# A change to a kernel

A Trainium2 kernel in raw Bass. Each change is traced through the code before it is run; then its result is given, and at the end why.

## The inputs

From the reference program:

~~~python
D_MODEL = 1024
BATCH = 1
SEQ = 2048
DEPTH = 1
DEC_BATCH = 8
DEC_SEQ = 4
PAST_LEN = 16384
PAGE_SIZE = 128
M_HEADS = 4
M_QK_DIM = 64
M_V_DIM = 128
M_WIDTH = M_HEADS * M_V_DIM
M_CHUNK = 128
FORGET_BIAS = 3.0
A_HEADS = 8
A_KV_HEADS = 2
A_GROUP = A_HEADS // A_KV_HEADS
A_HEAD_DIM = 64
A_WIDTH = A_HEADS * A_HEAD_DIM
WINDOW = 128
ROPE_THETA = 10000.0
D_FF = 2816
CONV_W = 3
EPS = 1e-6
SPLIT_SIZES = (M_HEADS * M_QK_DIM, M_HEADS * M_QK_DIM, M_WIDTH, M_WIDTH, M_HEADS, M_HEADS,
               A_WIDTH, A_KV_HEADS * A_HEAD_DIM, A_KV_HEADS * A_HEAD_DIM, 2 * D_MODEL)
D_IN_PROJ = sum(SPLIT_SIZES)
kernel_name = "hybrid_mlstm_swa_convffn_step"
F32 = jnp.float32
_drawn_inputs = setup_inputs
def setup_inputs(seed: int = 0) -> dict:
    key = jax.random.key(seed)
    ks = jax.random.split(key, 24)
    nrm = jax.random.normal
    D = D_MODEL
    return {
        "x_prompt": nrm(ks[0], (BATCH, SEQ, D), F32),
        "x_sample": nrm(ks[1], (DEC_BATCH, DEC_SEQ, D), F32),
        "state_mlstm_C": 0.5 * nrm(ks[2], (DEPTH, DEC_BATCH, M_HEADS, M_QK_DIM, M_V_DIM), F32),
        "state_mlstm_n": 0.5 * nrm(ks[3], (DEPTH, DEC_BATCH, M_HEADS, M_QK_DIM), F32),
        "state_mlstm_m": nrm(ks[4], (DEPTH, DEC_BATCH, M_HEADS), F32),
        "cache_swa_k": nrm(ks[5], (DEPTH, DEC_BATCH, WINDOW, A_KV_HEADS, A_HEAD_DIM), F32),
        "cache_swa_v": nrm(ks[6], (DEPTH, DEC_BATCH, WINDOW, A_KV_HEADS, A_HEAD_DIM), F32),
        "state_ffn_conv": nrm(ks[7], (DEPTH, DEC_BATCH, CONV_W - 1, 2 * D_FF), F32),
        "g_mix": 1.0 + 0.05 * nrm(ks[8], (DEPTH, D), F32),
        "w_in": nrm(ks[9], (DEPTH, D, D_IN_PROJ), F32) * D ** -0.5,
        "b_igate": 0.1 * nrm(ks[10], (DEPTH, M_HEADS), F32),
        "b_fgate": FORGET_BIAS + 0.5 * nrm(ks[11], (DEPTH, M_HEADS), F32),
        "g_mhead": 1.0 + 0.05 * nrm(ks[12], (DEPTH, M_HEADS, M_V_DIM), F32),
        "a_sinks": 0.5 * nrm(ks[13], (DEPTH, A_KV_HEADS, A_GROUP), F32),
        "w_a": nrm(ks[14], (DEPTH, M_WIDTH, D), F32) * M_WIDTH ** -0.5,
        "w_b": nrm(ks[15], (DEPTH, A_WIDTH, D), F32) * A_WIDTH ** -0.5,
        "w_out": nrm(ks[16], (DEPTH, D, D), F32) * D ** -0.5,
        "g_ffn": 1.0 + 0.05 * nrm(ks[17], (DEPTH, D), F32),
        "w_up": nrm(ks[18], (DEPTH, D, 2 * D_FF), F32) * D ** -0.5,
        "w_conv": nrm(ks[19], (DEPTH, CONV_W, 2 * D_FF), F32) * CONV_W ** -0.5,
        "b_conv": 0.02 * nrm(ks[20], (DEPTH, 2 * D_FF), F32),
        "w_down": nrm(ks[21], (DEPTH, D_FF, D), F32) * D_FF ** -0.5,
        "g_final": 1.0 + 0.05 * nrm(ks[22], (D,), F32),
    }
def setup_inputs(seed=0):
    import zlib
    import numpy as np
    out = dict(_drawn_inputs(seed))
    spreads = {}
    factors = {'g_mhead': 3.567, 'a_sinks': 122.508, 'b_conv': 3.761}
    for name, (base, spread) in spreads.items():
        noise = np.random.default_rng([zlib.crc32(name.encode()), seed]).standard_normal(out[name].shape)
        drawn = base * np.exp(spread * noise) if base else spread * noise
        out[name] = __import__('jax').numpy.asarray(drawn.astype(out[name].dtype))
    for name, factor in factors.items():
        out[name] = (out[name] * factor).astype(out[name].dtype)
    return out
~~~

## The kernel

This version passes the check below. Parts that the changes do not touch are left out, as marked.

~~~python
from contextlib import ExitStack
import concourse.bass as bass
from concourse import mybir
F32 = mybir.dt.float32
F32R = mybir.dt.float32r
ALU = mybir.AluOpType
ACT = mybir.ActivationFunctionType
AX = mybir.AxisListType
P = 128
D = 1024
KT = D // P
SEQ = 2048
CHUNKS = SEQ // P
SEQS, STEPS = 8, 4
SAMP = SEQS * STEPS
MH, DK, DV = 4, 64, 128
DA = DV + 1
AH, KVH, HD = 8, 2, 64
AG = AH // KVH
WIN = 128
# ... lines 21 to 23 left out
SCALE = 0.125
NEG = -1e30
C_QK, C_MV, C_MO, C_AQ, C_AK, C_AV, C_IF, C_END = 0, 512, 1024, 1536, 2048, 2176, 2304, 2312
PROJ = [(C_QK, 512), (C_MV, 512), (C_MO, 512), (C_AQ, 512), (C_AK, 264)]
def constants():
# ... lines 29 to 33 left out
    parts = {}
# ... lines 35 to 38 left out
    parts["mask"] = np.where(causal, 0.0, NEG)
    parts["mask_s"] = np.where(causal & same, 0.0, NEG)
# ... lines 41 to 47 stand in the diff
    own = (blk[None, 0:SAMP] == row[:, None]) & ((i % STEPS)[None, 0:SAMP] <= step[:, None])
    parts["samp"] = np.concatenate([np.where(i[None, :] >= step[:, None], 0.0, NEG), np.where(own, 0.0, NEG)], 1)
# ... lines 50 to 56 left out
    return at, np.concatenate([np.asarray(v, np.float32) for v in parts.values()], 1)
CAT, _C = constants()
ROWS = [(0, C_QK, 512), (512, C_MV, 512), (1024, C_AQ, 512), (1536, C_AK, 264)]
# ... lines 60 to 62 left out
    def wait(engine, name, count):
        if not (isinstance(count, int) and count <= 0):
            engine.wait_ge(ev(name), count)
    xns, prs = scratch["normed"], scratch["rows"]
    N = CHUNKS + 1
    NP = len(ROWS)
    ident, ones = sb("a_ident", [P, P]), sb("a_ones", [P, P])
    gmix = sb("a_gmix", [P, KT])
    half = sb("a_half", [P, 1])
# ... lines 72 to 257 left out
SPANS = 5
TB = (SEQ + SAMP) // SPANS
MO = 4
SGN = MO + 2 * KT
GUNITS = SPANS * SGN
GRAWS, GWS = 3, 3
SLOTS = (1, 2, 1, 1, 1, 2, 1, 2)
EARLY, LATE = 6, 6
# ... lines 266 to 285 stand in the diff
    small_b = sb("small_b", [P, 8])
    sink = sb("sink", [P, AH])
    sinkr, sinkj = sb("sinkr", [P, KVH]), sb("sinkj", [P, KVH, AG])
    half = sb("half", [P, 4])
    rope = [sb(f"rope{i}", [P, 2, HD]) for i in range(2)]
    qk = [sb(f"qk{i}", [P, 512]) for i in range(2)]
    va = [sb(f"va{i}", [P, MH, DA]) for i in range(2)]
    ar = [sb(f"ar{i}", [P, 776]) for i in range(2)]
    aq = [sb(f"aq{i}", [P, AG, KVH, HD]) for i in range(2)]
    ak = [sb(f"ak{i}", [P, KVH, HD]) for i in range(2)]
# ... lines 296 to 298 left out
    ball, acall = sb("ball", [P, N, 4]), sb("acall", [P, N, 4])
    bm = sb("bm", [P, 8])
    adiag = sb("adiag", [P, MH, P])
    am = sb("am", [P, MH, P])
    rm, nmx = sb("rm", [P, 4]), sb("nmx", [P, 4])
    m0 = sb("m0", [P, 4])
    ex, exo = sb("ex", [P, 8]), sb("exo", [P, 8])
    isc = sb("isc", [P, 4])
    wx, wxo = sb("wx", [P, 8]), sb("wxo", [P, 8])
# ... lines 308 to 313 left out
    kw = sb("kw", [P, MH, DK])
# ... lines 315 to 319 left out
    ktr = sb("ktr", [P, 2, P])
    var = sb("var", [P, 2, KVH, HD])
# ... lines 322 to 324 left out
    smx, snm, sk, ske, sum_, sden, srd = ([sb(f"{t}{i}", [P, 4]) for i in range(2)] for t in ("smx", "snm", "sk", "ske", "sum", "sden", "srd"))
    ht = [sb(f"ht{i}", [P, 8, P]) for i in range(2)]
    kc = sb("kc", [P, SEQS, P])
    vc = sb("vc", [P, SEQS, KVH, HD])
    kct = sb("kct", [P, SEQS, P])
    cs = sb("cs", [P, 2, SEQS, DA])
# ... lines 331 to 335 left out
    wl = [sb(f"gwl{i}", [P, KT * P], F32R) for i in range(GWS)]
    xs = sb("gxs", [P, KT * TB])
# ... lines 338 to 348 stand in the diff
    p45 = pb("p45", [P, 2, 512])
    p67 = pb("p67", [P, 2, 512])
    P_LAST, P_KT, P_PV = p2[:, 8:16], p2[:, 32:160], p2[:, 256:512]
# ... lines 352 to 354 left out
    def bc(ap, shape):
        return ap.to_broadcast(shape)
# ... lines 357 to 362 stand in the diff
    def _(sp):
        def rows_load(n):
            if n > N:
                return
# ... lines 367 to 381 stand in the diff
        def unit_load(u):
            if u >= GUNITS:
# ... lines 384 to 386 left out
            dst = raw[u % GRAWS][:]
# ... lines 388 to 408 left out
        sp.dma_start(cst[:], a["consts"]).then_inc(ev("cst_in"), 16)
# ... lines 410 to 469 stand in the diff
        sp.wait_ge(ev("hh_out1"), 16 * (CHUNKS // 2))
    def unit_act(act, u):
        wait(act, "gmm", u + 1)
        wait(act, f"sg_out{u % 2}", 16 * (u // 2))
        act.activation(sgo[u % 2][:], pp[:, u % 2, 0:TB], ACT.Copy).then_inc(ev("g_read"), 1)
# ... lines 475 to 499 left out
    def units_act(act, n, k):
        for u, h in PLACES[n][k]:
            if h == 1:
                unit_act(act, u)
                unit_high(act, u + GWS)
    def units_dve(dve, n, k):
        for u, h in PLACES[n][k]:
            if h == 0:
                unit_x(dve, u)
                unit_low(dve, u + GWS - 1)
# ... lines 510 to 546 left out
    def rotate(dve, n, q):
# ... lines 548 to 554 left out
        dve.tensor_tensor(s[:, :, 0:H2], r[:, :, H2:HD], bc(sin[:, :, 0:H2], [P, 10, H2]), ALU.mult)
        dve.tensor_tensor(s[:, :, H2:HD], r[:, :, 0:H2], bc(sin[:, :, H2:HD], [P, 10, H2]), ALU.mult).then_inc(ev("rot_done"), 1)
# ... lines 557 to 562 stand in the diff
        for g in range(KVH):
            half_of = lambda t: t[:, 256 * g:256 * g + 256].rearrange("p (j d) -> p j d", j=AG)
            ins = pool.tensor_tensor(aq[q][:, :, g, :], half_of(rc), half_of(rs), ALU.add)
        ins.then_inc(ev("aq_ready"), 1)
    def mix_pe_tr(pe, n, q):
        rows_ready(pe, n)
        wait(pe, "aq_ready", n)
        wait(pe, "pt_ready", 2 * n - 2)
        for j in range(AG):
            mm = pe.transpose(p45[:, 1, j * P:j * P + P], aq[q][:, j].rearrange("p a b -> p (a b)"), K("ident"))
        mm.then_inc(ev("aq_tr"), 1)
# ... lines 574 to 579 stand in the diff
        mm.then_inc(ev("qk_tr"), 1)
    def mix_pe_a(pe, n, q):
        wait(pe, "adiag_ready", n)
        wait(pe, "hmt_ready", n - 1)
        pe.matmul(p3[:], K("ones"), adiag[:].rearrange("p h s -> p (h s)"), start=True, stop=True
# ... lines 585 to 591 stand in the diff
                           qkt[r:r + DK, 2 + h // 2, :], start=True, stop=True)
        mm.then_inc(ev("s_done"), 1)
    def mix_pe_last(pe, n, q, last="last"):
        wait(pe, "mx_ready", n)
        wait(pe, "kt_ready", n)
        wait(pe, "hat_ready", 2 * n - 2)
        pe.matmul(P_LAST, K(last), bm[:], start=True, stop=True).then_inc(ev("last_done"), 1)
    def mix_pe_scores(pe, n, q, i):
# ... lines 600 to 605 left out
        for jj in range(2):
            for g in range(KVH):
                r = HD * g
                mm = pe.matmul(p45[:, g, jj * 256:jj * 256 + 256], aqt[r:r + HD, 2 * i + jj, :],
                               ktr[r:r + HD, :, :].rearrange("p a b -> p (a b)"), start=True, stop=True)
# ... lines 611 to 617 stand in the diff
                           start=True, stop=True)
        mm.then_inc(ev("inter_done"), 1)
    def mix_pe_str(pe, n, q):
        wait(pe, "sb_ready", n)
        wait(pe, "am_ready", n)
        for h in range(MH):
            mm = pe.transpose(p3[:, h * P:h * P + P], sbuf[:, h, :], K("ident"))
        mm.then_inc(ev("s_tr"), 1)
    def mix_pe_intra(pe, n, q):
        wait(pe, "st_ready", n)
        wait(pe, "inr_ready", n)
        for h in range(MH):
            mm = pe.matmul(p67[:, h % 2, DA * (h // 2):DA * (h // 2) + DA], st[:, h, :], va[q][:, h, :],
                           start=True, stop=True)
        mm.then_inc(ev("intra_done"), 1)
# ... lines 633 to 662 left out
    def mix_pe_hm(pe, n, q):
        wait(pe, "hm_ready", n)
        wait(pe, "st_ready", n)
        for h in range(MH):
            mm = pe.transpose(p3[:, h * P:h * P + P], hm[:, h, :], K("ident"))
        mm.then_inc(ev("hm_tr"), 1)
    def mix_dve_a(dve, n, q):
# ... lines 670 to 677 stand in the diff
        wait(dve, "dx_ready", n - 1)
# ... lines 679 to 681 left out
        dve.tensor_reduce(rm[:], am[:], AX.X, ALU.max).then_inc(ev("rm_ready"), 1)
# ... lines 683 to 692 left out
    def mix_dve_s(dve, n, q):
        wait(dve, "s_done", n)
        wait(dve, "dx_ready", n)
        wait(dve, "s_tr", n - 1)
        for e in range(2):
            ins = dve.scalar_tensor_tensor(sbuf[:, e::2, :], p67[:, e, 0:256].rearrange("p (h s) -> p h s", h=2), SCALE,
                                           dx[:, e::2, :], ALU.mult, ALU.mult)
        ins.then_inc(ev("sb_ready"), 1)
    def mix_dve_last(dve, n, q):
# ... lines 702 to 708 stand in the diff
        wait(dve, "mxl_ready", n)
        dve.tensor_tensor(m0[:], m0[:], P_LAST[:, 0:4], ALU.add).then_inc(ev("m_ready"), 1)
# ... lines 711 to 717 stand in the diff
        dve.tensor_reduce(smx[i][:], sm[i][:], AX.X, ALU.max).then_inc(ev("smx1_ready"), 1)
        wait(dve, "smx1_ready", 2 * n - 1 + i)
        dve.tensor_tensor(pair(smx[i][:]), pair(smx[i][:]), sinks(i), ALU.max).then_inc(ev("smx2_ready"), 1)
        wait(dve, "smx2_ready", 2 * n - 1 + i)
        wait(dve, "p_ready", 2 * n - 3 + i)
        dve.tensor_scalar(snm[i][:], smx[i][:], -1.0, None, ALU.mult)
        dve.tensor_tensor(pair(sk[i][:]), sinks(i), pair(smx[i][:]), ALU.subtract).then_inc(ev("sk_ready"), 1)
    def mix_dve_pn(dve, n, q, i):
        wait(dve, "p_ready", 2 * n - 1 + i)
        dve.tensor_tensor(sden[i][:], ske[i][:], sum_[i][:], ALU.add).then_inc(ev("sden_ready"), 1)
# ... lines 728 to 730 left out
        dve.tensor_tensor(sm[i][:], sm[i][:], bc(srd[i][:, :, None], [P, AG, 256]), ALU.mult).then_inc(ev("pn_ready"), 1)
    def mix_dve_inter(dve, n, q):
        wait(dve, "inter_done", n)
        wait(dve, "isc_ready", n)
        wait(dve, "nu_ready", n - 1)
        for e in range(2):
            ins = dve.tensor_tensor(inr[:, e::2, :], p67[:, e, 0:2 * DA].rearrange("p (h s) -> p h s", h=2),
                                    bc(isc[:, e::2, None], [P, 2, DA]), ALU.mult)
        ins.then_inc(ev("inr_ready"), 1)
    def mix_dve_isc(dve, n, q):
        wait(dve, "exo_ready", n)
        dve.tensor_scalar(isc[:], exo[:, 0:4], SCALE, None, ALU.mult).then_inc(ev("isc_ready"), 1)
# ... lines 743 to 759 left out
    def mix_dve_h2(dve, n, q):
        wait(dve, "hq_ready", n)
        dve.tensor_reduce(hv[:], hq[:], AX.X, ALU.add).then_inc(ev("hv1_ready"), 1)
        wait(dve, "hv1_ready", n)
        dve.tensor_scalar(hv[:], hv[:], 1.0 / DV, EPS, ALU.mult, ALU.add).then_inc(ev("hv2_ready"), 1)
    def mix_dve_h3(dve, n, q):
        wait(dve, "hr_ready", n)
# ... lines 767 to 775 stand in the diff
        ins.then_inc(ev("c_ready"), 1)
    def mix_act_tr(act, n, q):
        wait(act, "aq_tr", n)
        wait(act, "sc_done", 2 * n - 2)
# ... lines 780 to 785 left out
    def mix_act_dx(act, n, q):
        wait(act, "ex_ready", n)
        wait(act, "sb_ready", n - 1)
        for h in range(MH):
            ins = act.activation(dx[:, h, :], am[:, h, :], ACT.Exp, bias=nmx[:, h:h + 1])
# ... lines 791 to 794 left out
    def mix_act_w(act, n, q):
        wait(act, "wx_ready", n)
# ... lines 797 to 803 stand in the diff
        wait(act, "sk_ready", 2 * n - 1 + i)
        wait(act, "sden_ready", 2 * n - 3 + i)
        act.activation(ske[i][:], sk[i][:], ACT.Exp)
        for x in range(AG):
            ins = act.activation(sm[i][:, x, :], sm[i][:, x, :], ACT.Exp, bias=snm[i][:, x:x + 1],
# ... lines 809 to 814 left out
    def mix_act_st(act, n, q):
        wait(act, "s_tr", n)
        wait(act, "intra_done", n - 1)
        act.activation(st[:], p3[:].rearrange("p (a b) -> p a b", a=4), ACT.Copy).then_inc(ev("st_ready"), 1)
    def mix_act_hm(act, n, q):
        wait(act, "hm_tr", n)
        hh_stored(act, n - 2, q)
        act.activation(ht[q][:, 0:4, :], p3[:].rearrange("p (a b) -> p a b", a=4), ACT.Copy).then_inc(ev("hmt_ready"), 1)
    def mix_act_ha(act, n, q, i):
        wait(act, "pv_done", 2 * n - 1 + i)
        hh_stored(act, n - 2, q)
        act.activation(blocks(ht[q])[:, :, i, :], P_PV.rearrange("p (g t) -> p g t", g=KVH), ACT.Copy
                       ).then_inc(ev("hat_ready"), 1)
    def mix_pool_v(pool, n, q):
        rows_ready(pool, n)
        wait(pool, "pv_done", 2 * n - 2)
# ... lines 831 to 837 stand in the diff
        wait(pool, "hn_ready", n)
        wait(pool, "hv1_ready", n - 1)
        pool.tensor_tensor(hq[:], hn[:], hn[:], ALU.mult).then_inc(ev("hq_ready"), 1)
    def mix_pool_h2(pool, n, q):
        wait(pool, "hv2_ready", n)
        wait(pool, "hm_ready", n - 1)
# ... lines 844 to 851 stand in the diff
    def samp_act_kc(act):
# ... lines 853 to 860 stand in the diff
            src = aqt[:, j, 0:SAMP].rearrange("p (b t) -> p b t", b=SEQS)
            dve.tensor_copy(aqp[:].rearrange("p (b j t) -> p b j t", b=SEQS, j=AG)[:, :, j], src)
            ins = dve.tensor_copy(adg.rearrange("p b (j t) -> p b j t", j=AG)[:, :, j], src)
        ins.then_inc(ev("aqz_ready"), 1)
# ... lines 865 to 871 stand in the diff
        for b in range(SEQS):
            for g in range(KVH):
# ... lines 874 to 926 stand in the diff
            own = ptn[0:SAMP, 256 + P * g:256 + P * g + P].rearrange("p (b i j t) -> p b i j t", b=SEQS, i=2, j=2)
# ... lines 928 to 930 left out
            for b in range(SEQS):
                for jj in range(2):
                    mm = pe.matmul(P_PV[HD * jj:HD * jj + HD, 64 * g + 8 * b:64 * g + 8 * b + 8], vc[:, b, g, :], t[:, b, :, jj, :],
# ... lines 934 to 948 stand in the diff
            for b in range(SEQS):
                for e in range(2):
                    r, c0 = DK * e, DA * j
                    mm = pe.matmul(p67[0:SAMP, e, c0:c0 + DA], qbz[r:r + DK, j, SAMP * b:SAMP * b + SAMP], cs[r:r + DK, j, b, :],
# ... lines 953 to 981 stand in the diff
        dve.wait_ge(ev("decs_done"), 1)
        dve.tensor_copy(decs[:], p2[:, 32:32 + 2 * SEQS]).then_inc(ev("decs_ready"), 1)
    def samp_dve_c(dve):
        dve.wait_ge(ev("decs_ready"), 1)
        for b in range(SEQS):
            dve.wait_ge(ev("cup_s"), b + 1)
            for j in range(2):
                ins = dve.scalar_tensor_tensor(cs[:, j, b, :], cs[:, j, b, :], decs[:, SEQS * j + b:SEQS * j + b + 1],
                                               p67[:, b % 2, DA * j:DA * j + DA], ALU.mult, ALU.add)
            ins.then_inc(ev("cs_ready"), 1)
    @block.tensor
    def _(pe):
        units_pe(pe, 0, 0)
# ... lines 995 to 1002 stand in the diff
            mix_pe_a(pe, n, q)
# ... lines 1004 to 1017 left out
            units_pe(pe, n, 5)
# ... lines 1019 to 1067 stand in the diff
            units_dve(dve, n, 0)
            mix_dve_sm(dve, n, q, 1)
# ... lines 1070 to 1075 left out
            units_dve(dve, n, 2)
            mix_dve_pn(dve, n, q, 1)
# ... lines 1078 to 1115 stand in the diff
        for u in range(GWS):
# ... lines 1117 to 1124 stand in the diff
            mix_act_dx(act, n, q)
            units_act(act, n, 1)
# ... lines 1127 to 1134 left out
            mix_act_pt(act, n, q, 1)
            units_act(act, n, 5)
# ... lines 1137 to 1179 stand in the diff
T = PT + BS * STEPS
GT, GROUPS = 6, 3
LAST = FT - GT * GROUPS
SPANS = 5
TB = (SEQ + SAMP) // SPANS
# ... lines 1185 to 1191 left out
MO = 4
SGN = MO + 2 * KT
# ... lines 1194 to 1204 left out
    units = [("branch", 0, i) for i in range(KT)] + [("out", 0, i) for i in range(KT)]
# ... lines 1206 to 1238 left out
    def wait(engine, name, count):
        if not (isinstance(count, int) and count <= 0):
            engine.wait_ge(ev(name), count)
    hhs, sgs = scratch["mixed"], scratch["gates"]
# ... lines 1243 to 1714 left out
def build(nc, a):
    scratch = {
        "normed": nc.dram_tensor("xn_rows", [P, KT, (CHUNKS + 1) * P], F32).ap(),
        "rows": nc.dram_tensor("proj_rows", [CHUNKS + 1, P, WROW], F32).ap(),
        "mixed": nc.dram_tensor("mixer_rows", [P, KT, SEQ + SAMP], F32).ap(),
        "gates": nc.dram_tensor("gate_rows", [SPANS, SGN, P, TB], F32).ap(),
# ... lines 1721 to 1723 left out
        def ev(name):
            if name not in events:
                events[name] = nc.alloc_semaphore(tag + name)
            return events[name]
# ... lines 1728 to 1744 left out
    xs = g["x_sample"].reshape(SAMP, D)
# ... lines 1746 to 1767 left out
    rope = np.stack([np.concatenate([cos, cos], -1), np.concatenate([-sin, sin], -1)], 2)
    ins = {
        "x": x, "xb": xb, "consts": _C, "rope": rope, "w_mix": wmix, "w_gate": gate, "w_br": br,
        "w_out": tiled(g["w_out"][0], KT), "w_up": up, "w_dn": w_dn, "w_dl": w_dl, "taps": taps, "conv_state": state,
        "g_mix": g["g_mix"][0].reshape(KT, P).T, "g_ffn": g["g_ffn"][0].reshape(KT, P).T,
        "g_final": g["g_final"].reshape(KT, P).T,
        "b_igate": g["b_igate"][0], "b_fgate": g["b_fgate"][0], "a_sinks": g["a_sinks"].reshape(-1),
# ... lines 1775 to 1804 left out
~~~

## The check

Each version is built for the chip and then run in the instruction-level simulator with its race detector on. The run must end, and the outputs must be finite and agree with the reference within bounds. A version can fail by a data race, a semaphore race, a deadlock, NaN or inf, wrong values, a read of memory that it has not written, or a refusal by the build. The simulator fills memory that was never written with NaN and refuses most reads of bytes that still belong to an earlier tile.

## Change 1, to the kernel above

~~~diff
--- before.py
+++ after.py
@@ -41,7 +41,7 @@
     parts["last"] = np.repeat((i == P - 1)[:, None], P, 1)
     parts["last_s"] = (i[:, None] == (blk * STEPS + STEPS - 1)[None, :])
     prev, cur = np.where(i[None, :] >= i[:, None], 0.0, NEG), np.where(causal, 0.0, NEG)
-    parts["band_first"] = np.concatenate([cur, np.full((P, P), NEG)], 1)
+    parts["band_first"] = np.concatenate([np.full((P, P), NEG), cur], 1)
     parts["band_even"] = np.concatenate([cur, prev], 1)
     parts["band_odd"] = np.concatenate([prev, cur], 1)
     row, step_head, step = i // (AG * STEPS), i // STEPS % AG, i % STEPS
@@ -266,20 +266,20 @@
 def unit_places():
     half = lambda h: (h // 2, h % 2)
     out, x = {0: [[half(h) for h in range(EARLY)]]}, EARLY
-    for n in range(1, CHUNKS + 1):
+    for n in range(1, CHUNKS + 2):
         out[n] = []
-        for w in SLOTS:
+        for w in SLOTS if n > 1 else (3,) * LATE:
             out[n].append([half(h) for h in range(x, x + w)])
             x += w
-    w = (2 * GUNITS - x) // LATE
-    out[CHUNKS + 1] = [[half(h) for h in range(x + w * k, x + w * k + w)] for k in range(LATE)]
+    assert x == 2 * GUNITS
     return out
 PLACES = unit_places()
 def mixer_phase(nc, a, scratch, ctx, ev, sb, pb):
     def wait(engine, name, count):
         if not (isinstance(count, int) and count <= 0):
             engine.wait_ge(ev(name), count)
-    N = CHUNKS + 1
+    N, S = CHUNKS + 1, 1
+    row_of = lambda n: n - 2 if n > S else CHUNKS
     xns, prs, hhs, sgs = scratch["normed"], scratch["rows"], scratch["mixed"], scratch["gates"]
     cst = sb("cst", [P, _C.shape[1]])
     K = lambda name, r=P: cst[0:r, CAT[name][0]:CAT[name][1]]
@@ -338,11 +338,10 @@
     xh, xl = sb("gxh", [P, KT, TB], F32R), sb("gxl", [P, KT, TB], F32R)
     sgo = [sb(f"gsgo{i}", [P, TB]) for i in range(2)]
     xst = xs[:].rearrange("p (k t) -> p k t", k=KT)
-    kwm = [t.rearrange("p (h b d) -> p h b d", h=2, b=SEQS) for t in
-           (xs[0:SAMP, 0:1024], ht[1][0:SAMP].rearrange("p a b -> p (a b)"))]
-    aqz, ptn = xs[:, 1024:2176], xs[:, 2176:2688]
+    aqz, ptn = sb("aqz", [P, SEQS * (P + 16)]), sb("ptn", [P, 512])
+    kwm = sb("kwm", [P, MH, SEQS, DK])
     qdiag = qbz[:].rearrange("p j (b x) -> p j b x", b=SEQS)[:, :, :, 0:STEPS]
-    adg = aqz.rearrange("p (b x) -> p b x", b=SEQS)[:, :, 0:16]
+    adg = aqz[:].rearrange("p (b x) -> p b x", b=SEQS)[:, :, 0:16]
     pp = pb("pp", [P, 2, 512])
     p2 = pb("p2", [P, 512])
     p3 = pb("p3", [P, 512])
@@ -357,6 +356,11 @@
     block = ctx.enter_context(nc.Block())
     def rows_ready(engine, n):
         engine.wait_ge(ev(f"rows_in{(n - 1) % 2}"), 64 * ((n + 1) // 2))
+    def cupped(engine, n):
+        if n == S:
+            engine.wait_ge(ev("cup_s"), SEQS)
+        else:
+            wait(engine, "cup", n - 1)
     def hh_stored(engine, n, q):
         wait(engine, f"hh_out{q}", 16 * ((n + 1) // 2) if n > 0 else 0)
     @block.sync
@@ -367,15 +371,17 @@
             q = (n - 1) % 2
             wait(sp, "kw_ready", n - 2)
             wait(sp, "qk_tr", n - 2)
-            wait(sp, "cup", n - 2)
+            cupped(sp, n - 2)
+            if n == S + 2:
+                sp.wait_ge(ev("sk_out"), 32)
             wait(sp, "rot_done", n - 2)
             wait(sp, "vr_ready", n - 2)
             for dst, c0, w in ((qk[q][:], 0, 512), (va[q][:, :, 0:DV], 512, 512), (ar[q][:], 1024, 776)):
-                src = prs[n - 1][:, c0:c0 + w]
+                src = prs[row_of(n)][:, c0:c0 + w]
                 if c0 == 512:
                     src = src.rearrange("p (h d) -> p h d", h=MH)
                 sp.dma_start(dst, src).then_inc(ev(f"rows_in{q}"), 16)
-            sp.dma_start(rope[q][:], a["rope"][n - 1]).then_inc(ev(f"rows_in{q}"), 16)
+            sp.dma_start(rope[q][:], a["rope"][row_of(n)]).then_inc(ev(f"rows_in{q}"), 16)
         def span_load(b):
             wait(sp, "gx_lo", KT * b)
             sp.dma_start(xst, xns[:, :, TB * b:TB * b + TB]).then_inc(ev("gx_in"), 16)
@@ -410,60 +416,58 @@
         sp.dma_start(gz[:], prs[:, :, 1792:1800].rearrange("n p c -> p n c")).then_inc(ev("gz_in"), 16)
         sp.dma_start(small_b[:, 0:4], a["b_igate"].partition_broadcast(P)).then_inc(ev("gz_in"), 16)
         sp.dma_start(small_b[:, 4:8], a["b_fgate"].partition_broadcast(P)).then_inc(ev("gz_in"), 16)
-        rows_load(1)
+        rows_load(S)
         sp.dma_start(sink[:], a["a_sinks"].partition_broadcast(P)).then_inc(ev("par_in"), 16)
+        sp.dma_start(kc[:], a["cache_k"]).then_inc(ev("kc_in"), 16)
+        sp.wait_ge(ev("m_ready"), 1)
+        sp.dma_start(m0[0:SAMP, :], a["state_m"]).then_inc(ev("m0_in"), 16)
         units(0, 0)
+        for h in range(MH):
+            r = DK * (h % 2)
+            sp.dma_start(cs[r:r + DK, h // 2], a["state_cn"][h]).then_inc(ev("cs_in"), 16)
+        sp.dma_start(vc[:].rearrange("p b g d -> p b (g d)"), a["cache_v"]).then_inc(ev("vc_in"), 16)
+        rows_load(S + 1)
         def rows_out(n):
-            if n < 1:
-                return
             wait(sp, "hmt_ready", n)
             wait(sp, "hat_ready", 2 * n)
-            sp.dma_start(hhs[:, :, (n - 1) * P:n * P], ht[(n - 1) % 2][:]).then_inc(ev(f"hh_out{(n - 1) % 2}"), 16)
-        for n in range(1, CHUNKS + 1):
+            q = (n - 1) % 2
+            dst, w = (hhs[:, :, SEQ:SEQ + SAMP], SAMP) if n == S else (hhs[:, :, (n - 2) * P:(n - 1) * P], P)
+            sp.dma_start(dst, ht[q][:, :, 0:w]).then_inc(ev(f"hh_out{q}"), 16)
+        sp.wait_ge(ev("ak_ready"), S)
+        sp.dma_start(a["o_sk"][:, WIN - STEPS:WIN, :], ak[0][0:SAMP].rearrange("p a b -> p (a b)")).then_inc(ev("sk_out"), 16)
+        sp.dma_start(a["o_sv"][:, WIN - STEPS:WIN, :], ar[0][0:SAMP, 640:768]).then_inc(ev("sk_out"), 16)
+        for k in range(LATE):
+            units(S, k)
+            if k == 2:
+                sp.wait_ge(ev("m_ready"), S + 1)
+                sp.dma_start(a["o_sm"], m0[STEPS - 1:SAMP:STEPS, :]).then_inc(ev("m_out"), 16)
+        for n in range(S + 1, N + 1):
             rows_load(n + 1)
             units(n, 0)
             rows_out(n - 1)
+            if n == S + 1:
+                sp.wait_ge(ev("cs_ready"), SEQS)
+                for h in range(MH):
+                    r = DK * (h % 2)
+                    sp.dma_start(a["o_scn"][h], cs[r:r + DK, h // 2]).then_inc(ev("res_out"), 16)
+                for old, dst in (("cache_k", "o_sk"), ("cache_v", "o_sv")):
+                    sp.dma_start(a[dst][:, 0:WIN - STEPS, :], a[old][STEPS:WIN].rearrange("w b d -> b w d")).then_inc(ev("res_out"), 16)
             for k in range(1, len(SLOTS)):
                 units(n, k)
-            if n == 2:
-                sp.dma_start(kc[:], a["cache_k"]).then_inc(ev("kc_in"), 16)
-                sp.dma_start(vc[:].rearrange("p b g d -> p b (g d)"), a["cache_v"]).then_inc(ev("vc_in"), 16)
-                for h in range(MH):
-                    r = DK * (h % 2)
-                    sp.dma_start(cs[r:r + DK, h // 2], a["state_cn"][h]).then_inc(ev("cs_in"), 16)
-                for old, dst in (("cache_k", "o_sk"), ("cache_v", "o_sv")):
-                    sp.dma_start(a[dst][:, 0:WIN - STEPS, :], a[old][STEPS:WIN].rearrange("w b d -> b w d")).then_inc(ev("res_out"), 16)
-        sp.wait_ge(ev("m_ready"), CHUNKS + 1)
-        sp.dma_start(a["o_pm"], m0[0:1, :]).then_inc(ev("m_out"), 16)
-        sp.wait_ge(ev("ak_ready"), CHUNKS)
-        sp.dma_start(a["o_pk"], ak[1].rearrange("p a b -> p (a b)")).then_inc(ev("res_out"), 16)
-        sp.dma_start(a["o_pv"], ar[1][:, 640:768]).then_inc(ev("res_out"), 16)
+                if n == N and k == 3:
+                    sp.dma_start(a["o_pk"], ak[0].rearrange("p a b -> p (a b)")).then_inc(ev("res_out"), 16)
+                    sp.dma_start(a["o_pv"], ar[0][:, 640:768]).then_inc(ev("res_out"), 16)
+                    sp.wait_ge(ev("m_ready"), N + 1)
+                    sp.dma_start(a["o_pm"], m0[0:1, :]).then_inc(ev("res_out"), 16)
+        rows_out(N)
         sp.wait_ge(ev("c_ready"), CHUNKS + 1)
         for h in range(MH):
             r = DK * (h % 2)
             sp.dma_start(a["o_pcn"][h], cst8[r:r + DK, h // 2, :]).then_inc(ev("res_out"), 16)
-        rows_out(CHUNKS)
-        sp.wait_ge(ev("m_out"), 16)
-        sp.wait_ge(ev("m0_clear"), 1)
-        sp.dma_start(m0[0:SAMP, :], a["state_m"]).then_inc(ev("m0_in"), 16)
-        rows_ready(sp, N)
-        wait(sp, "ak_ready", N)
-        sp.dma_start(a["o_sk"][:, WIN - STEPS:WIN, :], ak[0][0:SAMP].rearrange("p a b -> p (a b)")).then_inc(ev("res_out"), 16)
-        sp.dma_start(a["o_sv"][:, WIN - STEPS:WIN, :], ar[0][0:SAMP, 640:768]).then_inc(ev("res_out"), 16)
-        for k in range(LATE):
-            units(N, k)
         for u in range(GUNITS - 2, GUNITS):
             unit_store(u)
-        sp.wait_ge(ev("m_ready"), N + 1)
-        sp.dma_start(a["o_sm"], m0[STEPS - 1:SAMP:STEPS, :]).then_inc(ev("res_out"), 16)
-        sp.wait_ge(ev("cs_ready"), SEQS)
-        for h in range(MH):
-            r = DK * (h % 2)
-            sp.dma_start(a["o_scn"][h], cs[r:r + DK, h // 2]).then_inc(ev("res_out"), 16)
-        wait(sp, "hmt_ready", N)
-        wait(sp, "hat_ready", 2 * N)
-        sp.dma_start(hhs[:, :, SEQ:SEQ + SAMP], ht[0][:, :, 0:SAMP]).then_inc(ev("hh_out0"), 16)
-        sp.wait_ge(ev("res_out"), 16 * (2 + 2 + MH + 2 + 1 + MH))
+        sp.wait_ge(ev("res_out"), 16 * (2 + 2 + 1 + 2 * MH))
+        sp.wait_ge(ev("m_out"), 16)
         for q in range(2):
             sp.wait_ge(ev(f"sg_out{q}"), 16 * GUNITS // 2)
         sp.wait_ge(ev("hh_out0"), 16 * (CHUNKS // 2 + 1))
@@ -557,6 +561,8 @@
     def pool_qk(pool, n, q):
         wait(pool, "rot_done", n)
         wait(pool, "k_tr", n - 2)
+        if n == S + 2:
+            pool.wait_ge(ev("sk_out"), 32)
         wait(pool, "aq_tr", n - 2)
         pool.tensor_tensor(ak[q][:].rearrange("p a b -> p (a b)"), rc[:, 512:640], rs[:, 512:640], ALU.add
                            ).then_inc(ev("ak_ready"), 1)
@@ -574,6 +580,8 @@
         wait(pe, "ak_ready", n)
         wait(pe, "hat_ready", 2 * n - 2)
         wait(pe, "m_ready", n)
+        if n == S + 1:
+            pe.wait_ge(ev("decs_ready"), 1)
         pe.transpose(P_KT, ak[q][:].rearrange("p a b -> p (a b)"), K("ident")).then_inc(ev("k_tr"), 1)
         for j in range(4):
             mm = pe.transpose(p45[:, 0, j * P:j * P + P], qk[q][:, j * P:j * P + P], K("ident"))
@@ -585,7 +593,9 @@
                   ).then_inc(ev("a_done"), 1)
     def mix_pe_s(pe, n, q):
         wait(pe, "qkt_ready", n)
-        wait(pe, "c_ready", n)
+        wait(pe, "c_ready", n - 1)
+        if n == S + 1:
+            pe.wait_ge(ev("cs_ready"), SEQS)
         for h in range(MH):
             r = DK * (h % 2)
             mm = pe.matmul(p67[:, h % 2, P * (h // 2):P * (h // 2) + P], qkt[r:r + DK, h // 2, :],
@@ -611,7 +621,7 @@
         mm.then_inc(ev("sc_done"), 1)
     def mix_pe_inter(pe, n, q):
         wait(pe, "sb_ready", n)
-        wait(pe, "c_ready", n)
+        wait(pe, "c_ready", n - 1)
         for h in range(MH):
             r, c0 = DK * (h % 2), DA * (h // 2)
             mm = pe.matmul(p67[:, h % 2, c0:c0 + DA], qkt[r:r + DK, h // 2, :], cst8[r:r + DK, h // 2, :],
@@ -670,8 +680,8 @@
         wait(dve, "last_done", n - 1)
         wait(dve, "wx_ready", n - 1)
         wait(dve, "a_done", n - 1)
-        dve.tensor_copy(bm[:, 0:4], ball[:, n - 1, :]).then_inc(ev("bm_ready"), 1)
-        dve.tensor_tensor(adiag[:], bc(K("ident")[:, None, :], [P, MH, P]), bc(acall[:, n - 1, :, None], [P, MH, P]), ALU.mult
+        dve.tensor_copy(bm[:, 0:4], ball[:, row_of(n), :]).then_inc(ev("bm_ready"), 1)
+        dve.tensor_tensor(adiag[:], bc(K("ident")[:, None, :], [P, MH, P]), bc(acall[:, row_of(n), :, None], [P, MH, P]), ALU.mult
                           ).then_inc(ev("adiag_ready"), 1)
     def mix_dve_max(dve, n, q, mask="mask"):
         wait(dve, "a_done", n)
@@ -702,7 +712,7 @@
         wait(dve, "last_done", n)
         wait(dve, "ex_ready", n)
         wait(dve, "wxo_ready", n - 1)
-        dve.tensor_tensor(wx[:, 0:4], acall[:, n - 1, :], P_LAST[:, 4:8], ALU.subtract)
+        dve.tensor_tensor(wx[:, 0:4], acall[:, row_of(n), :], P_LAST[:, 4:8], ALU.subtract)
         dve.tensor_tensor(wx[:, 4:8], m0[:], P_LAST[:, 4:8], ALU.subtract).then_inc(ev("wx_ready"), 1)
         wait(dve, "wx_ready", n)
         dve.tensor_copy(m0[:], P_LAST[:, 4:8]).then_inc(ev("mxl_ready"), 1)
@@ -711,7 +721,7 @@
     def mix_dve_sm(dve, n, q, i):
         wait(dve, "sc_done", 2 * n - 1 + i)
         wait(dve, "p_tr", 2 * n - 3 + i)
-        band = K("band_first") if n == 1 else K("band_odd" if q else "band_even")
+        band = K("band_first") if n == S + 1 else K("band_odd" if q else "band_even")
         dve.scalar_tensor_tensor(sm[i][:], p45[:].rearrange("p a (b c) -> p (a b) c", b=2), SCALE,
                                  bc(band[:, None, :], [P, AG, 256]), ALU.mult, ALU.add).then_inc(ev("sm_ready"), 1)
         wait(dve, "sm_ready", 2 * n - 1 + i)
@@ -767,9 +777,9 @@
         wait(dve, "hm_tr", n - 1)
         dve.tensor_tensor(hm[:], hn[:], bc(hr[:, :, None], [P, MH, DV]), ALU.mult).then_inc(ev("hm_ready"), 1)
     def mix_dve_c(dve, n, q):
-        wait(dve, "cup", n)
+        wait(dve, "cup", n - 1)
         wait(dve, "decp_ready", n)
-        wait(dve, "c_ready", n)
+        wait(dve, "c_ready", n - 1)
         for j in range(2):
             ins = dve.scalar_tensor_tensor(cst8[:, j, :], cst8[:, j, :], decp[:, j:j + 1], p67[:, 0, DA * j:DA * j + DA],
                                            ALU.mult, ALU.add)
@@ -797,7 +807,7 @@
         wait(act, "kw_ready", n - 1)
         act.activation(wxo[:], wx[:], ACT.Exp).then_inc(ev("wxo_ready"), 1)
         wait(act, "wxo_ready", n)
-        wait(act, "c_ready", n)
+        wait(act, "c_ready", n - 1)
         act.activation(decp[0:DK, :], wxo[0:DK, 4:8:2], ACT.Copy)
         act.activation(decp[DK:P, :], wxo[DK:P, 5:8:2], ACT.Copy).then_inc(ev("decp_ready"), 1)
     def mix_act_p(act, n, q, i):
@@ -831,7 +841,7 @@
         pool.tensor_tensor(var[:, q], ar[q][:, 640:768].rearrange("p (h d) -> p h d", h=KVH), bc(K("ones")[:, 0:1, None], [P, KVH, HD]), ALU.mult).then_inc(ev("vr_ready"), 1)
     def mix_pool_kw(pool, n, q):
         wait(pool, "wxo_ready", n)
-        wait(pool, "cup", n - 1)
+        cupped(pool, n - 1)
         pool.tensor_tensor(kw[:], qk[q][:, 256:512].rearrange("p (h d) -> p h d", h=MH),
                            bc(wxo[:, 0:4, None], [P, MH, DK]), ALU.mult).then_inc(ev("kw_ready"), 1)
     def mix_pool_h1(pool, n, q):
@@ -844,8 +854,8 @@
         pool.tensor_tensor(hr[:], hv[:], half[:, 0:4], ALU.pow).then_inc(ev("hr_ready"), 1)
     def samp_pe_kc(pe):
         pe.wait_ge(ev("kc_in"), 16)
-        wait(pe, "qkt_ready", N)
-        wait(pe, "aqt_ready", N)
+        wait(pe, "qkt_ready", S)
+        wait(pe, "aqt_ready", S)
         for b in range(SEQS):
             mm = pe.transpose(p45[:, b // 4, (b % 4) * P:(b % 4) * P + P], kc[:, b, :], K("ident"))
         mm.then_inc(ev("kc_tr"), 1)
@@ -853,8 +863,8 @@
         act.wait_ge(ev("kc_tr"), 1)
         act.activation(kct[:], p45[:].rearrange("p a (b c) -> p (a b) c", b=4), ACT.Copy).then_inc(ev("kct_ready"), 1)
     def samp_dve_q(dve):
-        wait(dve, "qkt_ready", N)
-        wait(dve, "aqt_ready", N)
+        wait(dve, "qkt_ready", S)
+        wait(dve, "aqt_ready", S)
         wait(dve, "aqz_clear", 1)
         dve.tensor_copy(qdiag, qkt[:, 0:2, 0:SAMP].rearrange("p j (b t) -> p j b t", b=SEQS)).then_inc(ev("qbd_ready"), 1)
         for j in range(AG):
@@ -865,7 +875,7 @@
     def samp_pe_scores(pe):
         pe.wait_ge(ev("kct_ready"), 1)
         pe.wait_ge(ev("aqz_ready"), 1)
-        wait(pe, "kt_ready", N)
+        wait(pe, "kt_ready", S)
         for g in range(KVH):
             r = HD * g
             pe.matmul(p45[:, g, P:P + SAMP], aqp[r:r + HD, :], ktr[r:r + HD, 0, 0:SAMP], start=True, stop=True)
@@ -874,53 +884,53 @@
                 r = HD * g
                 mm = pe.matmul(p45[:, g, 0:P], aqz[r:r + HD, P * b:P * b + P], kct[r:r + HD, b, :],
                                start=(b == 0), stop=(b == SEQS - 1))
-        mm.then_inc(ev("sc_done"), 1)
+        mm.then_inc(ev("sc_done"), 2)
     def samp_dve_sm(dve):
         t, x, k = sm[0][:].rearrange("p a b -> p (a b)")[:, 0:2 * (P + SAMP)].rearrange("p (g c) -> p g c", g=KVH), smx[0], sk[0]
-        wait(dve, "sc_done", 2 * N - 1)
-        wait(dve, "p_tr", 2 * N - 2)
+        wait(dve, "sc_done", 2 * S - 1)
+        wait(dve, "p_tr", 2 * S - 2)
         dve.scalar_tensor_tensor(t, p45[:, :, 0:P + SAMP], SCALE, bc(K("samp")[:, None, :], [P, KVH, P + SAMP]), ALU.mult, ALU.add
-                                 ).then_inc(ev("sm_ready"), 1)
-        wait(dve, "sm_ready", 2 * N - 1)
-        dve.tensor_reduce(x[:, 0:KVH], t, AX.X, ALU.max).then_inc(ev("smx1_ready"), 1)
-        wait(dve, "smx1_ready", 2 * N - 1)
+                                 ).then_inc(ev("sm_ready"), 2)
+        wait(dve, "sm_ready", 2 * S - 1)
+        dve.tensor_reduce(x[:, 0:KVH], t, AX.X, ALU.max).then_inc(ev("smx1_ready"), 2)
+        wait(dve, "smx1_ready", 2 * S - 1)
         dve.wait_ge(ev("sinkr_ready"), 1)
-        dve.tensor_tensor(x[:, 0:KVH], x[:, 0:KVH], sinkr[:], ALU.max).then_inc(ev("smx2_ready"), 1)
-        wait(dve, "smx2_ready", 2 * N - 1)
+        dve.tensor_tensor(x[:, 0:KVH], x[:, 0:KVH], sinkr[:], ALU.max).then_inc(ev("smx2_ready"), 2)
+        wait(dve, "smx2_ready", 2 * S - 1)
         dve.tensor_scalar(snm[0][:, 0:KVH], x[:, 0:KVH], -1.0, None, ALU.mult)
-        dve.tensor_tensor(k[:, 0:KVH], sinkr[:], x[:, 0:KVH], ALU.subtract).then_inc(ev("sk_ready"), 1)
+        dve.tensor_tensor(k[:, 0:KVH], sinkr[:], x[:, 0:KVH], ALU.subtract).then_inc(ev("sk_ready"), 2)
     def samp_act_p(act):
-        wait(act, "sk_ready", 2 * N - 1)
+        wait(act, "sk_ready", 2 * S - 1)
         act.activation(ske[0][:, 0:KVH], sk[0][:, 0:KVH], ACT.Exp)
         for g in range(KVH):
             t = sm[0][:].rearrange("p a b -> p (a b)")[:, g * (P + SAMP):(g + 1) * (P + SAMP)]
             ins = act.activation(t, t, ACT.Exp, bias=snm[0][:, g:g + 1], accum_out=sum_[0][:, g:g + 1])
-        ins.then_inc(ev("p_ready"), 1)
+        ins.then_inc(ev("p_ready"), 2)
     def samp_dve_pn(dve):
         t = sm[0][:].rearrange("p a b -> p (a b)")[:, 0:2 * (P + SAMP)].rearrange("p (g c) -> p g c", g=KVH)
-        wait(dve, "p_ready", 2 * N - 1)
-        dve.tensor_tensor(sden[0][:, 0:KVH], ske[0][:, 0:KVH], sum_[0][:, 0:KVH], ALU.add).then_inc(ev("sden_ready"), 1)
-        wait(dve, "sden_ready", 2 * N - 1)
-        dve.reciprocal(srd[0][:, 0:KVH], sden[0][:, 0:KVH]).then_inc(ev("srd_ready"), 1)
-        wait(dve, "srd_ready", 2 * N - 1)
-        dve.tensor_tensor(t, t, bc(srd[0][:, 0:KVH, None], [P, KVH, P + SAMP]), ALU.mult).then_inc(ev("pn_ready"), 1)
+        wait(dve, "p_ready", 2 * S - 1)
+        dve.tensor_tensor(sden[0][:, 0:KVH], ske[0][:, 0:KVH], sum_[0][:, 0:KVH], ALU.add).then_inc(ev("sden_ready"), 2)
+        wait(dve, "sden_ready", 2 * S - 1)
+        dve.reciprocal(srd[0][:, 0:KVH], sden[0][:, 0:KVH]).then_inc(ev("srd_ready"), 2)
+        wait(dve, "srd_ready", 2 * S - 1)
+        dve.tensor_tensor(t, t, bc(srd[0][:, 0:KVH, None], [P, KVH, P + SAMP]), ALU.mult).then_inc(ev("pn_ready"), 2)
     def samp_pe_ptr(pe):
-        wait(pe, "pn_ready", 2 * N - 1)
+        wait(pe, "pn_ready", 2 * S - 1)
         for g in range(KVH):
             t = sm[0][:].rearrange("p a b -> p (a b)")[:, g * (P + SAMP):(g + 1) * (P + SAMP)]
             pe.transpose(p45[:, 0, P * g:P * g + P], t[:, 0:P], K("ident"))
             mm = pe.transpose(p45[0:SAMP, 0, 256 + P * g:256 + P * g + P], t[:, P:P + SAMP], K("ident"))
-        mm.then_inc(ev("p_tr"), 1)
+        mm.then_inc(ev("p_tr"), 2)
     def samp_act_pt(act):
-        wait(act, "p_tr", 2 * N - 1)
+        wait(act, "p_tr", 2 * S - 1)
         act.activation(ptn[0:SAMP, 256:512], p45[0:SAMP, 0, 256:512], ACT.Copy)
-        act.activation(ptn[:, 0:256], p45[:, 0, 0:256], ACT.Copy).then_inc(ev("pt_ready"), 1)
+        act.activation(ptn[:, 0:256], p45[:, 0, 0:256], ACT.Copy).then_inc(ev("pt_ready"), 2)
     def samp_pe_pv(pe):
-        wait(pe, "pt_ready", 2 * N - 1)
-        wait(pe, "vr_ready", N)
+        wait(pe, "pt_ready", 2 * S - 1)
+        wait(pe, "vr_ready", S)
         pe.wait_ge(ev("decs_ready"), 1)
-        wait(pe, "m_ready", N + 1)
-        wait(pe, "hat_ready", 2 * N - 2)
+        wait(pe, "m_ready", S + 1)
+        wait(pe, "hat_ready", 2 * S - 2)
         pe.wait_ge(ev("vc_in"), 16)
         for g in range(KVH):
             t = ptn[:, P * g:P * g + P].rearrange("p (b i j t) -> p b i j t", b=SEQS, i=2, j=2)
@@ -934,15 +944,15 @@
                                    start=False, stop=(b == SEQS - 1))
         mm.then_inc(ev("pv_done"), 2)
     def samp_act_ha(act):
-        wait(act, "pv_done", 2 * N)
-        hh_stored(act, N - 2, 0)
+        wait(act, "pv_done", 2 * S)
+        hh_stored(act, S - 2, 0)
         for g in range(KVH):
             for i in range(2):
                 src = P_PV[:, 64 * g:64 * g + 64].rearrange("p (b i t) -> p b i t", b=SEQS, i=2)[:, :, i, :]
                 ins = act.activation(ht[0][:, 4 + 2 * g + i, 0:SAMP].rearrange("p (b t) -> p b t", b=SEQS), src, ACT.Copy)
         ins.then_inc(ev("hat_ready"), 2)
     def samp_pe_inter(pe):
-        wait(pe, "sb_ready", N)
+        wait(pe, "sb_ready", S)
         pe.wait_ge(ev("qbd_ready"), 1)
         pe.wait_ge(ev("cs_in"), 16 * MH)
         for j in range(2):
@@ -953,29 +963,28 @@
                                    start=(b == 0), stop=(b == SEQS - 1))
         mm.then_inc(ev("inter_done"), 1)
     def samp_pe_dec(pe):
-        wait(pe, "wxo_ready", N)
-        wait(pe, "m_ready", N + 1)
-        wait(pe, "hat_ready", 2 * N - 2)
+        wait(pe, "wxo_ready", S)
+        wait(pe, "m_ready", S + 1)
+        wait(pe, "hat_ready", 2 * S - 2)
         for h in range(MH):
             r = DK * (h % 2)
             mm = pe.matmul(p2[r:r + DK, 32 + SEQS * (h // 2):32 + SEQS * (h // 2) + SEQS],
                            bc(wxo[0:SAMP, 4 + h:5 + h], [SAMP, DK]), K("lastsel", SAMP), start=True, stop=True)
         mm.then_inc(ev("decs_done"), 1)
     def samp_pool_kw(pool):
-        wait(pool, "kw_ready", N)
-        hh_stored(pool, CHUNKS, 1)
+        wait(pool, "kw_ready", S)
         for h in range(MH):
-            ins = pool.tensor_tensor(kwm[h // 2][:, h % 2], bc(kw[0:SAMP, h, None, :], [SAMP, SEQS, DK]),
+            ins = pool.tensor_tensor(kwm[0:SAMP, h], bc(kw[0:SAMP, h, None, :], [SAMP, SEQS, DK]),
                                      bc(K("seqsel", SAMP)[:, :, None], [SAMP, SEQS, DK]), ALU.mult)
         ins.then_inc(ev("kwm_ready"), 1)
     def samp_pe_cup(pe):
         pe.wait_ge(ev("kwm_ready"), 1)
-        wait(pe, "nu_ready", N)
+        wait(pe, "nu_ready", S)
         for b in range(SEQS):
             wait(pe, "cs_ready", b - 1)
             for h in range(MH):
                 r = DK * (h % 2)
-                mm = pe.matmul(p67[r:r + DK, b % 2, DA * (h // 2):DA * (h // 2) + DA], kwm[h // 2][:, h % 2, b, :],
+                mm = pe.matmul(p67[r:r + DK, b % 2, DA * (h // 2):DA * (h // 2) + DA], kwm[0:SAMP, h, b, :],
                                va[0][0:SAMP, h, :], start=True, stop=True)
             mm.then_inc(ev("cup_s"), 1)
     def samp_dve_decs(dve):
@@ -995,8 +1004,28 @@
         pe.wait_ge(ev("cst_in"), 16)
         pe.wait_ge(ev("vones_ready"), 1)
         gates_pe(pe)
-        mix_pe_tr(pe, 1, 0)
-        for n in range(1, CHUNKS + 1):
+        mix_pe_tr(pe, S, 0)
+        mix_pe_s(pe, S, 0)
+        mix_pe_a(pe, S, 0)
+        samp_pe_kc(pe)
+        units_pe(pe, S, 0)
+        mix_pe_last(pe, S, 0, "last_s")
+        samp_pe_scores(pe)
+        units_pe(pe, S, 1)
+        mix_pe_str(pe, S, 0)
+        samp_pe_inter(pe)
+        units_pe(pe, S, 2)
+        samp_pe_ptr(pe)
+        samp_pe_dec(pe)
+        mix_pe_intra(pe, S, 0)
+        units_pe(pe, S, 3)
+        samp_pe_pv(pe)
+        samp_pe_cup(pe)
+        units_pe(pe, S, 4)
+        mix_pe_hm(pe, S, 0)
+        mix_pe_tr(pe, S + 1, 1)
+        units_pe(pe, S, 5)
+        for n in range(S + 1, N + 1):
             q = (n - 1) % 2
             mix_pe_scores(pe, n, q, 0)
             mix_pe_s(pe, n, q)
@@ -1019,49 +1048,55 @@
             mix_pe_pv(pe, n, q, 1)
             units_pe(pe, n, 6)
             mix_pe_hm(pe, n, q)
-            mix_pe_tr(pe, n + 1, 1 - q)
+            if n < N:
+                mix_pe_tr(pe, n + 1, 1 - q)
             units_pe(pe, n, 7)
-        mix_pe_s(pe, N, 0)
-        mix_pe_a(pe, N, 0)
-        samp_pe_kc(pe)
-        units_pe(pe, N, 0)
-        mix_pe_last(pe, N, 0, "last_s")
-        samp_pe_scores(pe)
-        units_pe(pe, N, 1)
-        mix_pe_str(pe, N, 0)
-        samp_pe_inter(pe)
-        units_pe(pe, N, 2)
-        samp_pe_ptr(pe)
-        samp_pe_dec(pe)
-        mix_pe_intra(pe, N, 0)
-        units_pe(pe, N, 3)
-        samp_pe_pv(pe)
-        samp_pe_cup(pe)
-        units_pe(pe, N, 4)
-        mix_pe_hm(pe, N, 0)
-        units_pe(pe, N, 5)
     @block.vector
     def _(dve):
+        dve.memset(m0[:], 0.0).then_inc(ev("m_ready"), 1)
         for u in range(GWS - 1):
             unit_low(dve, u)
         units_dve(dve, 0, 0)
         dve.memset(cst8[:], 0.0).then_inc(ev("c_ready"), 1)
-        dve.memset(m0[:], 0.0).then_inc(ev("m_ready"), 1)
-        dve.memset(ktr[:, 1, :], 0.0)
-        dve.memset(var[:, 1], 0.0)
+        dve.memset(p67[:], 0.0)
         for q in range(2):
             ins = dve.memset(va[q][:, :, DV:DA], 1.0)
         ins.then_inc(ev("vones_ready"), 1)
         gates_dve(dve)
-        rotate(dve, 1, 0)
+        rotate(dve, S, 0)
         dve.wait_ge(ev("par_in"), 16)
         dve.wait_ge(ev("cst_in"), 16)
-        mix_dve_a(dve, 1, 0)
+        mix_dve_a(dve, S, 0)
         dve.tensor_tensor(sinkj[:], sink[:].rearrange("p (g j) -> p g j", g=KVH), bc(K("jsel")[:, None, :], [P, KVH, AG]), ALU.mult
                           ).then_inc(ev("sinkj_ready"), 1)
         dve.wait_ge(ev("sinkj_ready"), 1)
         dve.tensor_reduce(sinkr[:], sinkj[:], AX.X, ALU.add).then_inc(ev("sinkr_ready"), 1)
-        for n in range(1, CHUNKS + 1):
+        dve.wait_ge(ev("m0_in"), 16)
+        mix_dve_max(dve, S, 0, "mask_s")
+        samp_dve_q(dve)
+        units_dve(dve, S, 0)
+        mix_dve_s(dve, S, 0)
+        mix_dve_isc(dve, S, 0)
+        samp_dve_sm(dve)
+        mix_dve_last(dve, S, 0)
+        units_dve(dve, S, 1)
+        mix_dve_inter(dve, S, 0)
+        samp_dve_pn(dve)
+        units_dve(dve, S, 2)
+        samp_dve_decs(dve)
+        rotate(dve, S + 1, 1)
+        mix_dve_h(dve, S, 0)
+        units_dve(dve, S, 3)
+        mix_dve_h2(dve, S, 0)
+        samp_dve_c(dve)
+        dve.wait_ge(ev("m_out"), 16)
+        dve.memset(m0[:], 0.0).then_inc(ev("m0_clear"), 1)
+        dve.wait_ge(ev("m0_clear"), 1)
+        mix_dve_h3(dve, S, 0)
+        units_dve(dve, S, 4)
+        mix_dve_a(dve, S + 1, 1)
+        units_dve(dve, S, 5)
+        for n in range(S + 1, N + 1):
             q = (n - 1) % 2
             mix_dve_sm(dve, n, q, 0)
             mix_dve_max(dve, n, q)
@@ -1078,38 +1113,16 @@
             units_dve(dve, n, 3)
             mix_dve_h(dve, n, q)
             units_dve(dve, n, 4)
-            rotate(dve, n + 1, 1 - q)
+            if n < N:
+                rotate(dve, n + 1, 1 - q)
             mix_dve_c(dve, n, q)
             units_dve(dve, n, 5)
             mix_dve_h2(dve, n, q)
-            if n < CHUNKS:
+            if n < N:
                 mix_dve_a(dve, n + 1, 1 - q)
             mix_dve_h3(dve, n, q)
             units_dve(dve, n, 6)
             units_dve(dve, n, 7)
-        dve.wait_ge(ev("m_out"), 16)
-        dve.memset(m0[:], 0.0).then_inc(ev("m0_clear"), 1)
-        mix_dve_a(dve, N, 0)
-        dve.wait_ge(ev("m0_in"), 16)
-        mix_dve_max(dve, N, 0, "mask_s")
-        samp_dve_q(dve)
-        units_dve(dve, N, 0)
-        mix_dve_s(dve, N, 0)
-        mix_dve_isc(dve, N, 0)
-        samp_dve_sm(dve)
-        mix_dve_last(dve, N, 0)
-        units_dve(dve, N, 1)
-        mix_dve_inter(dve, N, 0)
-        samp_dve_pn(dve)
-        units_dve(dve, N, 2)
-        samp_dve_decs(dve)
-        mix_dve_h(dve, N, 0)
-        mix_dve_h2(dve, N, 0)
-        units_dve(dve, N, 3)
-        mix_dve_h3(dve, N, 0)
-        samp_dve_c(dve)
-        units_dve(dve, N, 4)
-        units_dve(dve, N, 5)
     @block.scalar
     def _(act):
         span_high(act, 0)
@@ -1117,8 +1130,23 @@
             unit_high(act, u)
         units_act(act, 0, 0)
         gates_act(act)
-        mix_act_tr(act, 1, 0)
-        for n in range(1, CHUNKS + 1):
+        mix_act_tr(act, S, 0)
+        mix_act_dx(act, S, 0)
+        samp_act_kc(act)
+        units_act(act, S, 0)
+        mix_act_w(act, S, 0)
+        samp_act_p(act)
+        units_act(act, S, 1)
+        mix_act_st(act, S, 0)
+        units_act(act, S, 2)
+        samp_act_pt(act)
+        units_act(act, S, 3)
+        samp_act_ha(act)
+        units_act(act, S, 4)
+        mix_act_hm(act, S, 0)
+        mix_act_tr(act, S + 1, 1)
+        units_act(act, S, 5)
+        for n in range(S + 1, N + 1):
             q = (n - 1) % 2
             mix_act_p(act, n, q, 0)
             units_act(act, n, 0)
@@ -1137,43 +1165,31 @@
             mix_act_ha(act, n, q, 1)
             units_act(act, n, 6)
             mix_act_hm(act, n, q)
-            mix_act_tr(act, n + 1, 1 - q)
+            if n < N:
+                mix_act_tr(act, n + 1, 1 - q)
             units_act(act, n, 7)
-        mix_act_dx(act, N, 0)
-        samp_act_kc(act)
-        units_act(act, N, 0)
-        mix_act_w(act, N, 0)
-        samp_act_p(act)
-        units_act(act, N, 1)
-        mix_act_st(act, N, 0)
-        units_act(act, N, 2)
-        samp_act_pt(act)
-        units_act(act, N, 3)
-        samp_act_ha(act)
-        units_act(act, N, 4)
-        mix_act_hm(act, N, 0)
-        units_act(act, N, 5)
     @block.gpsimd
     def _(pool):
         pool.memset(half[:], -0.5).then_inc(ev("half_ready"), 1)
         pool.memset(qbz[:], 0.0)
+        pool.memset(aqz[:], 0.0).then_inc(ev("aqz_clear"), 1)
         pool.wait_ge(ev("half_ready"), 1)
         pool.wait_ge(ev("cst_in"), 16)
-        pool_qk(pool, 1, 0)
-        for n in range(1, CHUNKS + 1):
+        pool_qk(pool, S, 0)
+        mix_pool_v(pool, S, 0)
+        mix_pool_kw(pool, S, 0)
+        samp_pool_kw(pool)
+        pool_qk(pool, S + 1, 1)
+        mix_pool_h1(pool, S, 0)
+        mix_pool_h2(pool, S, 0)
+        for n in range(S + 1, N + 1):
             q = (n - 1) % 2
             mix_pool_v(pool, n, q)
             mix_pool_kw(pool, n, q)
             mix_pool_h1(pool, n, q)
-            pool_qk(pool, n + 1, 1 - q)
+            if n < N:
+                pool_qk(pool, n + 1, 1 - q)
             mix_pool_h2(pool, n, q)
-        mix_pool_v(pool, N, 0)
-        wait(pool, "gx_lo", KT * SPANS)
-        pool.memset(aqz, 0.0).then_inc(ev("aqz_clear"), 1)
-        mix_pool_kw(pool, N, 0)
-        samp_pool_kw(pool)
-        mix_pool_h1(pool, N, 0)
-        mix_pool_h2(pool, N, 0)
 BLOCKS = 2
 PT = SEQ // BLOCKS
 BS = SEQS // BLOCKS
~~~

### Trace

1. The hunks in order.
- constants: `band_first` halves swap.
- `unit_places`: chunk 1 gets six slots of 3, chunks 2..17 get SLOTS.
- `S = 1`, `row_of`.
- `aqz`, `ptn`, `kwm` become SBUF tensors of their own.
- `cupped` is added; `rows_load` uses it with `sk_out`.
- SP: cache, state and output DMAs are reordered, with `m_out`, `sk_out` and `res_out` counts.
- `pool_qk`: `sk_out` wait.
- PE: `decs_ready` and `cs_ready` waits for n=2; `c_ready` waits become n-1.
- DVE: `row_of` indices, band choice, `cup` n-1.
- sample helpers: N becomes S, increments of 2.
- the other four engine programs: the sample chunk runs first, `p67` is zeroed, `n < N` guards are added.

2. Places. SGN = 4+16 = 20, GUNITS = 100, so 200 halves. 6 + 6*3 + 16*11 = 200; SLOTS sums to 11. The assert holds, and chunk 17 ends at half 199.

3. Rows and bands. `row_of(1)` = 16, `row_of(2)` = 0, `row_of(17)` = 15. Chunk 2 has q=1, so its keys lie in slot 1 and the sample's in slot 0. `band_first` = [NEG, cur] hides slot 0. Chunk 17 has q=0 and takes `band_even` = [cur, prev]. Are slots 0 of `ktr` and `var` written before chunk 2 reads them? The sample does `kt_ready` and `mix_pool_v(S)`, so the removed zeroing is replaced by finite data times zero weights.

4. `c_ready`: the memset gives 1 and `mix_dve_c` runs for n=2..17, so before chunk n the count is n-1; the final count is 17, and SP waits `CHUNKS + 1` = 17. `cup` before chunk n is n-2, after it n-1, matching `wait(dve, "cup", n - 1)`. `cupped(pool, 1)` waits `cup_s` 8; `cupped(pool, 2)` waits `cup` 1. The body of the prompt `cup` matmul is left out; a wait on these counts there cannot be checked.

5. Doubled semaphores. The sample adds 2 to `sc_done`, `sm_ready`, `sk_ready`, `p_ready`, `pn_ready`, `p_tr`, `pt_ready`. Sample waits ask 1 and see 2. Chunk 2 asks `sc_done` 3 for i=0, `p_tr` 1, `p_ready` 1, `sden_ready` 1: the first needs the chunk's own increment, the others the sample's. `mix_act_tr(2)` asks `sc_done` 2 and `mix_pe_tr(2)` asks `pt_ready` 2. All agree.

6. `p67` at the start. `samp_pe_inter` writes only partitions 0:32, but `mix_dve_inter` reads 128 partitions and columns 0:258. Columns 0:256 come from `mix_pe_s(S)`; 256 and 257 on the rest come from `dve.memset(p67[:], 0.0)`. PE waits `vones_ready`, which a later memset on the FIFO Vector queue raises, before touching `p67`. A 4-byte memset into PSUM is legal by the Trainium skill's PSUM page. Does the next chunk overwrite the sample's update? `mix_pe_s(2)` waits `cs_ready` 8, after the last DVE read of `p67`.

7. `p2`. `decs` sit in columns 32:48, inside `P_KT`. `samp_pe_pv` and `mix_pe_tr(2)` both wait `decs_ready`; the latter also waits `hat_ready` 2 and `m_ready` 2. So the bank's reader and writer are ordered.

8. `p45` and `qkt`. `samp_pe_kc` waits `qkt_ready` and `aqt_ready`; scores wait `kct_ready`; transposes wait `pn_ready`, behind the DVE read. `samp_dve_q` reads `aqt` before `aqz_ready`, which precedes `sc_done` 2, the count that `mix_act_tr(2)` needs. Its lines for `qkt` are left out.

9. New tensors. `aqz` is 8*144*4 = 4608 B, `ptn` 2048 B, `kwm` 4*8*64*4 = 8192 B: 14848 B more per partition. The total cannot be formed, since many allocations are left out; this stays a risk. `aqz` is zeroed by Pool with `aqz_clear`, and `qbz` by the memset ahead of it, on the same partitions per core; `samp_dve_q` waits that. `adg` steps 144, so block b lands at 128b+16b, as the matmul slices want. `kwm[0:SAMP, h]` is written and read under the same index, with `kwm_ready` between.

10. `m0`. DVE's first instruction zeroes it, `m_ready` 1; SP loads `state_m`; DVE waits `m0_in` before `mix_dve_max(S)`. `mix_dve_last(S)` makes `m_ready` 2; SP stores `o_sm`; DVE waits `m_out` 16 and zeroes again, waiting `m0_clear`. Final `m_ready` is 1+17 = 18 = `N + 1`.
Can that `m_out` wait lock up? SP reaches the store after units (S,2), while DVE has passed units (S,3). PE needs `m_ready` 2, raised before DVE units (S,1). No cycle shows.

11. Sample order across engines. Pool's `pool_qk(S + 1)` waits `rot_done` 2, from DVE after `samp_dve_decs`. That waits PE `samp_pe_dec`, which needs `wxo_ready` and `m_ready` only. `mix_dve_h(S)` then gives Pool's `h1` its `hn_ready`; `h2` waits `hq_ready`, `samp_dve_c` waits `cup_s`, and PE's `cup` waits `nu_ready`, already raised by `mix_dve_h`. `rows_load(2)` is issued before SP waits for `ak_ready` 1. `rows_load(3)` waits `cup_s` 8 and `sk_out` 32, both reached without row 3.

12. Reuse of `ak[0]` and `ar[0]` by chunk 3: both output DMAs add to `sk_out`, and 32 is their full total, waited by SP and Pool. A partial count cannot pass. `ht[0]` is stored once for the sample; `hh_stored(1, 0)` asks 16 for chunk 3. Final counts: nine odd chunks and eight even, as waited.

13. The last outputs: `o_pk` reads `ak[0]` at n=17, k=3, with no `ak_ready` wait; the old one is gone. Does another wait cover it? PE runs `mix_pe_tr(17)`, which waits `rows_ready` and `ak_ready` 17, before `units_pe(16, 7)`. Chunk 17's halves start at 189, so k=3 is half 193, unit 96. The tail stores `GUNITS - 2` onwards, so stores inside `units` trail by two: unit 94 by then. Unit 94's Scalar copy is at half 189, needs `gmm` 95, and PE produces it after that transpose. If the store waits for that copy, as its data demands, both DMAs are ordered. The store's body is left out, so this closes by inference.

14. `res_out`: 4 `o_scn`, 2 cache, 2 key/value, 1 `o_pm`, 4 `o_pcn` = 13 = 2+2+1+8. `m_out` 16 has one source. `rows_out(17)` needs nothing that SP issues later, since unit loads and store 97 precede it.

15. Weighing. No certain fault appears. The riskiest access is the read of `ak[0]` and `ar[0]` for `o_pk` and `o_pv`, closed through PE's `wait(pe, "ak_ready", n)` ahead of unit 94. Next come the 14848 bytes and unseen waits. The forecast is that the version passes.

Verdict before the run: it passes the check (chance of passing: 73 in 100).

### Result

The version passed the check. It also gave the right result on a Trainium2 chip.

## Why change 1 passed

A near version read memory that it had not written, or went out of bounds:

~~~text
RuntimeError: Attempt to read data for psum tensor p67 (id: 11) accessed memory that's partially uninitialized
~~~

From that version to this one:

~~~diff
--- before.py
+++ after.py
@@ -1059,4 +1059,5 @@
         units_dve(dve, 0, 0)
         dve.memset(cst8[:], 0.0).then_inc(ev("c_ready"), 1)
+        dve.memset(p67[:], 0.0)
         for q in range(2):
             ins = dve.memset(va[q][:, :, DV:DA], 1.0)
~~~

The place most easily broken is the first read of `p67`'s columns 256 and 257 in the sample chunk. `mix_dve_inter` reads 128 partitions and columns 0 to 257 of both banks. `mix_pe_s` fills columns 0 to 255 on all partitions, but `samp_pe_inter` writes `p67[0:SAMP, e, c0:c0 + DA]`, so only 32 partitions get columns 256 and 257.

The added `dve.memset(p67[:], 0.0)` supplies the rest. A later memset on the same queue raises `vones_ready`, and PE waits for that before its `p67` matmuls. VectorE runs as a strict FIFO and may write 4-byte values to PSUM, by the Trainium skill's PSUM page.

The near version lacks exactly that line and stops with "psum tensor p67 (id: 11) accessed memory that's partially uninitialized". The message names the tensor, not the reader; `mix_dve_inter` is the likely one. In the kernel before the change the sample chunk came last, and earlier prompt chunks had written those columns through `mix_pe_intra`.

The deciding rule, that in the simulator most reads may touch only written bytes, comes from the stated check and the message. What the near version does on a chip was not run.

The trace in hindsight. Step 6 decided it: it split the read into columns 0:256 from `mix_pe_s(S)` and columns 256 and 257 from the memset, and found the wait that orders them. 

Some steps rested on left-out lines: the prompt `cup` matmul in step 4, the `qkt` copy in step 8, the space total in step 9, `nu_ready` and `hn_ready` in step 11, and the store body in steps 13 and 14. The result shows that the 14848 added bytes fit and that no race was reported on `o_pk` or `o_pv`; it does not show which hidden wait orders them.

To carry over. When a chunk that writes only some partitions of a PSUM tile is moved from last to first, list every partition and column its full-height reads cover, and find who writes each before that read.
